# A change to a kernel

A Trainium2 kernel in raw Bass. Each change is traced through the code before it is run; then its result is given, and at the end why.

## The inputs

From the reference program:

~~~python
D_MODEL = 1024
BATCH = 1
SEQ = 2048
DEPTH = 1
POOL_WINDOWS = (2, 4, 8, 16)
POOL_GROUPS = 4
POOL_GROUP_DIM = D_MODEL // 8
POOL_WIDTH = POOL_GROUPS * POOL_GROUP_DIM
HEAD_DIM = 64
ATT_PATTERNS = ((128, 1), (512, 4), (2048, 16))
HEADS_PER_GROUP = 4
N_ATT_HEADS = HEADS_PER_GROUP * len(ATT_PATTERNS)
ATT_WIDTH = N_ATT_HEADS * HEAD_DIM
ATT_OUT_WIDTH = HEADS_PER_GROUP * HEAD_DIM
ALIBI_MAX_BIAS = 8.0
ATT_BLOCK = 128
IN_WIDTH = POOL_WIDTH + 3 * ATT_WIDTH + 2 * D_MODEL
N_EXPERT_GROUPS = 4
EXPERTS_PER_GROUP = 8
N_EXPERTS = N_EXPERT_GROUPS * EXPERTS_PER_GROUP
EXPERT_TOPK = 2
D_EXPERT = D_MODEL // 2
MOE_BLOCK = 128
RMS_EPS = 1e-6
kernel_name = 'hybrid_pool_dilated_attn_hmoe_block'
_drawn_inputs = setup_inputs
def setup_inputs(seed: int = 0) -> dict:
    key = jax.random.key(seed)
    ks = jax.random.split(key, 24)
    f32 = jnp.float32
    L, D = DEPTH, D_MODEL
    def nrm(k, shape, scale):
        return jax.random.normal(k, shape, f32) * scale
    return {
        'x': nrm(ks[0], (BATCH, SEQ, D), 1.0),
        'c': nrm(ks[1], (BATCH, D), 1.0),
        'w_ada': nrm(ks[2], (L, D, 6 * D), 0.5 * D ** -0.5),
        'b_ada': nrm(ks[3], (L, 6 * D), 0.02),
        'g_pre_mix': 1.0 + nrm(ks[4], (L, D), 0.02),
        'g_post_mix': 1.0 + nrm(ks[5], (L, D), 0.02),
        'g_pre_ffn': 1.0 + nrm(ks[6], (L, D), 0.02),
        'g_post_ffn': 1.0 + nrm(ks[7], (L, D), 0.02),
        'w_in': nrm(ks[8], (L, D, IN_WIDTH), D ** -0.5),
        'w_pool_group': nrm(ks[9], (L, POOL_GROUPS, POOL_GROUP_DIM, POOL_GROUP_DIM), POOL_GROUP_DIM ** -0.5),
        'pool_scale': 1.0 + nrm(ks[10], (L, POOL_WIDTH), 0.02),
        'w_branch_pool': nrm(ks[11], (L, POOL_WIDTH, D), POOL_WIDTH ** -0.5),
        'w_branch_att': nrm(ks[12], (L, ATT_OUT_WIDTH, D), ATT_OUT_WIDTH ** -0.5),
        'w_out': nrm(ks[13], (L, D, D), D ** -0.5),
        'w_group_router': nrm(ks[14], (L, D, N_EXPERT_GROUPS), D ** -0.5),
        'b_group_router': nrm(ks[15], (L, N_EXPERT_GROUPS), 0.01),
        'w_expert_router': nrm(ks[16], (L, D, N_EXPERTS), D ** -0.5),
        'b_expert_router': nrm(ks[17], (L, N_EXPERTS), 0.01),
        'w_exp_gate': nrm(ks[18], (L, N_EXPERTS, D, D_EXPERT), D ** -0.5),
        'w_exp_up': nrm(ks[19], (L, N_EXPERTS, D, D_EXPERT), D ** -0.5),
        'w_exp_down': nrm(ks[20], (L, N_EXPERTS, D_EXPERT, D), D_EXPERT ** -0.5),
    }
def setup_inputs(seed=0):
    import zlib
    import numpy as np
    out = dict(_drawn_inputs(seed))
    spreads = {}
    factors = {'g_post_ffn': 8.0, 'b_group_router': 4.119, 'b_expert_router': 3.374}
    for name, (base, spread) in spreads.items():
        noise = np.random.default_rng([zlib.crc32(name.encode()), seed]).standard_normal(out[name].shape)
        drawn = base * np.exp(spread * noise) if base else spread * noise
        out[name] = jnp.asarray(drawn.astype(out[name].dtype))
    for name, factor in factors.items():
        out[name] = (out[name] * factor).astype(out[name].dtype)
    return out
~~~

## The kernel

This version passes the check below. Parts that the changes do not touch are left out, as marked.

~~~python
from contextlib import ExitStack
import concourse.bass as bass
from concourse import mybir
P = 128
D = 1024
SEQ = 2048
KD = D // P
TILES = SEQ // P
TG = SEQ // 512
POOL_WINDOWS = (2, 4, 8, 16)
POOL_TILES = len(POOL_WINDOWS)
HEADS = 12
HPG = 4
DILATIONS = (1, 4, 16)
PAIRS_OF_GROUP = HPG // 2
IN_TILES = (4 * P + 3 * HEADS * 64 + 2 * D) // P
Q_TILE, K_TILE, V_TILE, GATE_TILE = 4, 10, 16, 22
EG, EPG = 4, 8
NE = EG * EPG
DE = 512
KE = DE // P
NB = 64
SUM_TILES = 20
NR = EG + NE
ADA_PAIR, ROW_PAIR, CUT_PAIR, ZERO_PAIR = 2, 11, 12, 14
KP_MIX = POOL_TILES + 2
EARLY_K = 5
CUT, CUT_RAW = 512, 4
EPS = 1e-6
# ... lines 30 to 35 left out
ds = bass.ds
class Chain:
    def __init__(self, eng, sem):
        self.eng, self.sem, self.at, self.n = eng, sem, 0, 0
    def link(self, ins):
        self.n += 1
        ins.then_inc(self.sem, 1)
        self.eng.wait_ge(self.sem, self.at + self.n)
    def turn(self, at):
        self.at, self.n = at, 0
class Scope:
    def __init__(self, nc, ctx, name):
        self.nc, self.ctx, self.name, self.sems = nc, ctx, name, []
        ctx.callback(self.clear)
    def sb(self, name, shape, dt=F32):
        return self.ctx.enter_context(self.nc.sbuf_tensor(f"{self.name}_{name}", shape, dt))
    def ps(self, name, shape, dt=F32):
        return self.ctx.enter_context(self.nc.psum_tensor(f"{self.name}_{name}", shape, dt))
    def sem(self, name):
        self.sems.append(self.nc.alloc_semaphore(f"{self.name}_{name}"))
        return self.sems[-1]
# ... lines 57 to 222 stand in the diff
        s = Scope(nc, ctx, "proj")
        w_rest = s.sb("w_rest", [P, 4 * D])
        cut = s.sb("cut", [P, 2, CUT])
        cut_loaded = [s.sem(f"cut_loaded{i}") for i in range(CUT_RAW)]
        cut_hi_ready, cut_lo_ready, cut_stored = (s.sem(n) for n in ("cut_hi_ready", "cut_lo_ready", "cut_stored"))
        ones = s.sb("ones", [P, 1])
        rest_loaded, rest_used, ones_ready, bias_loaded, row_summed, row_added, gain_loaded, mod_ready, mod_stored, zeroed, sum_zeroed = (
            s.sem(n) for n in ("rest_loaded", "rest_used", "ones_ready", "bias_loaded", "row_summed", "row_added", "gain_loaded",
                               "mod_ready", "mod_stored", "zeroed", "sum_zeroed"))
        raw = s.sb("raw", [P, 2, KD, P])
        w_hi = s.sb("w_hi", [P, 2, KD, P], F32R)
        w_lo = s.sb("w_lo", [P, 2, KD, P], F32R)
        out = s.sb("out", [P, 2, SEQ])
        sums = s.sb("sums", [P, 2, SEQ])
        inv = s.sb("inv", [P, 16])
        psum = s.ps("psum", [P, 2, TG, 512])
        loaded = [s.sem(f"loaded{i}") for i in range(2)]
        hi_ready = [s.sem(f"hi_ready{i}") for i in range(2)]
        lo_ready = [s.sem(f"lo_ready{i}") for i in range(2)]
        summed = [s.sem(f"summed{i}") for i in range(2)]
        taken = [s.sem(f"taken{i}") for i in range(2)]
        tile_done = [s.sem(f"tile_done{i}") for i in range(2)]
# ... lines 245 to 250 stand in the diff
        mod_row = w_rest[0:1, :]
# ... lines 252 to 257 stand in the diff
                return w_branch_pool[0, ds(t * P, P), cols]
            return w_branch_att[0, ds((t - POOL_TILES) * P, P), cols] if t < KP_MIX else w_out[0, ds((t - KP_MIX) * P, P), cols]
        def later_cut(n, part):
            t, cols = n * CUT // D, ds(n * CUT % D, CUT)
            return branch_cut[part, ds(t * P, P), cols] if t < KP_MIX else out_cut[part, ds((t - KP_MIX) * P, P), cols]
        def later_of(j):
            return [n for n in range(4 * (j - CUT_PAIR), 4 * (j - CUT_PAIR) + 4) if 0 <= n < LATER]
        def later_raw(n):
            return w_rest[:, ds((n % CUT_RAW) * CUT, CUT)]
        with nc.Block() as block:
            @block.sync
            def _(sp):
                def load(j, u):
                    sp.dma_start(raw[:, u, :, :], w_in[0, :, ds((2 * j + u) * P, P)].rearrange("(k p) f -> p k f", p=P)
                                 ).then_inc(loaded[u], 16)
                def store(j, u):
                    sp.wait_ge(tile_done[u], j + 1)
                    sp.dma_start(proj[ds((2 * j + u) * P, P), :], out[:, u, :]).then_inc(stored[u], 16)
                def load_later(n):
# ... lines 277 to 291 stand in the diff
                        sp.wait_ge(rest_used, j - ADA_PAIR + 1)
                        sp.dma_start(w_rest[:, :], ada[:, j - ADA_PAIR, 2 * D:6 * D]).then_inc(rest_loaded, 16)
                    if j == ADA_PAIR + KD:
                        sp.wait_ge(rest_used, KD + 1)
                        sp.dma_start(mod_row, b_ada[0:1, 2 * D:6 * D]).then_inc(bias_loaded, 16)
                    if j == ROW_PAIR:
                        sp.wait_ge(row_added, 8)
                        for n, g in enumerate(gains):
                            sp.dma_start(gain_of(n), g[0:1, :]).then_inc(gain_loaded, 16)
                    if j == CUT_PAIR:
                        sp.wait_ge(mod_ready, 3)
                        sp.dma_start(mod_dram, mod_row).then_inc(mod_stored, 16)
# ... lines 304 to 308 left out
                    if j >= ZERO_PAIR:
                        for n in range(4 * (j - ZERO_PAIR), 4 * (j - ZERO_PAIR) + 4):
                            sp.dma_start(y_sum[ds(n * P, P), :], zero).then_inc(sum_zeroed, 16)
                for u in range(2):
                    store(PAIRS - 1, u)
                for u in range(2):
                    sp.wait_ge(stored[u], 16 * PAIRS)
                sp.wait_ge(sum_zeroed, 16 * SUM_TILES)
# ... lines 317 to 327 stand in the diff
                            act.wait_ge(cut_stored, 32 * n)
                        nc.scalar.activation(cut[:, 0, :].bitcast(F32R), later_raw(n), ACT.Copy).then_inc(cut_hi_ready, 1)
                        act.wait_ge(cut_lo_ready, n + 1)
                        for part in range(2):
# ... lines 332 to 337 stand in the diff
                        pool.tensor_tensor(w_lo[:, u, :, :], raw[:, u, :, :], w_hi[:, u, :, :], ALU.subtract
                                           ).then_inc(lo_ready[u], 1)
                    for n in later_of(j):
                        pool.wait_ge(cut_hi_ready, n + 1)
                        pool.tensor_tensor(cut[:, 1, :].bitcast(F32R), later_raw(n), cut[:, 0, :], ALU.subtract).then_inc(cut_lo_ready, 1)
            @block.tensor
# ... lines 344 to 362 stand in the diff
                for n in range(8):
                    if n < TG:
                        pe.wait_ge(taken[0], TG * ROW_PAIR + n + 1)
                    else:
                        pe.wait_ge(row_added, n - TG + 1)
                    pe.matmul(psum[0:1, 0, n % TG, :], ones[:, :], acc[:, ds(n * 512, 512)], start=True, stop=True).then_inc(row_summed, 1)
                pe.wait_ge(row_added, 8)
                with pe.Fori(ROW_PAIR, PAIRS) as j:
                    pair_of_tiles(j)
            @block.vector
            def _(dve):
                chain = Chain(dve, steps)
                dve.memset(ones[:, :], 1.0).then_inc(ones_ready, 1)
                for u in range(2):
                    dve.sem_inc(taken[u], TG)
# ... lines 378 to 383 stand in the diff
                    for tg in range(TG):
                        dve.wait_ge(summed[u], TG * j + TG + tg + 1)
                        ins = dve.tensor_copy(view[:, ds(tg * per, per), :],
                                              psum[:, u, tg, :].rearrange("p (m r) -> p m r", r=dilation))
                        ins.then_inc(taken[u], 1)
                for j in range(POOL_TILES // 2):
                    for u in range(2):
# ... lines 391 to 394 left out
                        dve.wait_ge(taken[u], TG * (j + 2))
                        chan = out[:, u, :]
                        reach, now = 1, chan
                        while reach < window:
                            new = sums[:, reach.bit_length() % 2, :]
# ... lines 400 to 403 left out
                        chain.link(dve.tensor_tensor(now[:, :head], now[:, :head], inv[:, :head], ALU.mult))
                        chain.link(dve.tensor_tensor(chan[:, :head], now[:, :head], chan[:, :head], ALU.subtract))
# ... lines 406 to 408 left out
                first = POOL_TILES // 2
                dve.memset(acc, 0.0).then_inc(rest_used, 1)
                for j in range(first, PAIRS):
# ... lines 412 to 414 left out
                    for u in range(2):
                        dve.wait_ge(stored[u], 16 * j)
                        take(j, u, DILATIONS[(j - first) % len(DILATIONS)] if j < FIRST_GATE else 1)
                        dve.wait_ge(taken[u], TG * j + 2 * TG)
                        dve.sem_inc(tile_done[u], 1)
                        k = j - ADA_PAIR
                        if u == 0 and 0 <= k < KD:
                            dve.wait_ge(rest_loaded, 16 * k + 16)
                            dve.wait_ge(rest_used, k + 1)
                            dve.scalar_tensor_tensor(out=acc, in0=w_rest[:, :], scalar=act_c[:, k:k + 1], in1=acc,
                                                     op0=ALU.mult, op1=ALU.add).then_inc(rest_used, 1)
# ... lines 426 to 431 left out
                    if j == ROW_PAIR - 1:
                        dve.wait_ge(bias_loaded, 16)
                        for n in range(8):
                            cols = ds(n * 512, 512)
# ... lines 436 to 444 left out
            def _(pool):
                pool.memset(ident[:, :], 0.0).then_inc(zeroed, 1)
                pool.wait_ge(zeroed, 1)
                pool.affine_select(out=ident[:, :], in_=ident[:, :], compare_op=ALU.not_equal, fill=1.0,
                                   base=0, pattern=[[-1, P]], channel_multiplier=1).then_inc(ready, 1)
                pool.wait_ge(ready, 1)
ROW = 66
MASKED = 1e38
def attend(nc, proj, ident, att, branch_cut, w_pool_group, pool_scale, wb_hi, wb_lo, wg, scale, pooled,
           w_group_router, w_expert_router, b_group_router, b_expert_router, wr, rbias):
    units = []
    for g, dilation in enumerate(DILATIONS):
        blocks_of_residue = TILES // dilation
        width = P if blocks_of_residue == 1 else 2 * P
        step = 512 // width
# ... lines 460 to 468 left out
    with ExitStack() as ctx:
# ... lines 470 to 474 left out
        bias = s.sb("bias", [P, 2, 2, 3 * 2 * P])
# ... lines 476 to 484 left out
        loaded = [s.sem(f"loaded{i}") for i in range(2)]
# ... lines 486 to 491 left out
        turned, copied = (turned0, turned1), (copied0, copied1)
# ... lines 493 to 509 left out
        with nc.Block() as block:
            @block.sync
            def _(sp):
                def load(q):
                    g, pair = divmod(q, PAIRS_OF_GROUP)
                    if q >= 2:
                        sp.wait_ge(scored, last_of[q - 2] + 1)
                        sp.wait_ge(turned1, turn_of[last_of[q - 2]] + 1)
                    for part, tile0 in enumerate((Q_TILE, K_TILE, V_TILE)):
                        sp.dma_start(qkv[:, q % 2, part, :], proj[ds((tile0 + 2 * g + pair) * P, P), :]
                                     ).then_inc((v_loaded if part == 2 else loaded)[q % 2], 16)
# ... lines 521 to 530 left out
                for n, (g, pair, b, step, width) in enumerate(units):
# ... lines 532 to 534 left out
                    rows = att[g].rearrange("(n i r) f -> r n i f", r=dilation, i=P)
# ... lines 536 to 547 left out
            def _(pool):
# ... lines 549 to 559 left out
                for m in range(4):
                    last = pool.tensor_copy(dist_own[:, ds(m * P, P)], own[:, P:2 * P])
# ... lines 562 to 598 left out
                def turn(index, tile):
                    for a in range(2):
                        if index:
                            pe.wait_ge(copied[a], index)
                        for m in range(4):
                            tr = pe.transpose(p_turn[:, a, ds(m * P, P)], tile(a, m), ident[:, :])
                        tr.then_inc(turned[a], 1)
# ... lines 606 to 703 left out
    w_hi, w_lo = (wo_hi[:, k, cols], wo_lo[:, k, cols]) if k < EARLY_K else (late_hi[:, k - EARLY_K, cols], late_lo[:, k - EARLY_K, cols])
    pe.matmul(bank, m_hi, w_hi, start=(k == 0), stop=False)
    pe.matmul(bank, m_hi, w_lo, start=False, stop=False)
    return pe.matmul(bank, m_lo, w_hi, start=False, stop=(k == KD - 1))
# ... lines 708 to 721 left out
        part = s.sb("part", [P, 2, 3, HPG])
# ... lines 723 to 726 left out
        psum = s.ps("psum", [P, 4, 512])
# ... lines 728 to 814 left out
            def _(pool):
                for k in range(EARLY_K):
                    pool.wait_ge(m_ready, 3 * k + 1)
                    for i, w in enumerate((wo_hi, wo_lo)):
                        pool.dma_start(w[:, k, :], out_cut[i, ds(k * P, P), :]).then_inc(out_loaded, 16)
                pool.wait_ge(y_summed, p_turn(UNITS - 1) + 1)
                for k in range(EARLY_K, KD):
                    for i, w in enumerate((w_hi, w_lo)):
                        pool.dma_start(w[:, k - EARLY_K, :], out_cut[i, ds(k * P, P), :]).then_inc(late_loaded[k - EARLY_K], 16)
# ... lines 824 to 833 left out
                def turn(p):
                    pe.wait_ge(o_ready, p + 1)
                    if p >= 2:
                        pe.wait_ge(o_lo_ready, p - 1)
                    for k in range(KA):
                        for i in range(2):
                            tr = pe.transpose(y[:, 1, ds((p % 2) * 512 + (2 * k + i) * P, P)], o[:, p % 2, i, ds(k * P, P)], ident[:, :])
                    tr.then_inc(o_turned, 1)
# ... lines 842 to 883 left out
                def high(p):
                    act.wait_ge(o_turned, p + 1)
                    nc.scalar.activation(o_tokens(o_hi, p), o_bank(p), ACT.Copy).then_inc(o_hi_ready, 1)
# ... lines 887 to 990 left out
        xt = s.sb("xt", [P, 2, D])
        sq = s.sb("sq", [P, D])
# ... lines 993 to 995 left out
        eps = s.sb("eps", [P, 1])
        ms, root, rstd = s.sb("ms", [P, 4]), s.sb("root", [P, 4]), s.sb("rstd", [P, 4])
# ... lines 998 to 1000 left out
        x_loaded = [s.sem(f"x_loaded{i}") for i in range(2)]
# ... lines 1002 to 1018 left out
                def load_x(t):
                    if t >= 2:
                        sp.wait_ge(x1_ready, t - 1)
                    sp.dma_start(xt[:, t % 2, :], x[0, ds(t * P, P), :]).then_inc(x_loaded[t % 2], 16)
# ... lines 1023 to 1039 left out
                def squares(src, wait, col, squared, rooted, count):
                    act.wait_ge(*wait)
                    if count >= 2:
                        act.wait_ge(recips, 2 * (count - 2) + 1)
                    nc.scalar.activation(sq[:, :], src, ACT.Square, accum_out=ms[:, col:col + 1]).then_inc(squared, 1)
                    act.wait_ge(squared, count)
                    nc.scalar.activation(root[:, col:col + 1], ms[:, col:col + 1], ACT.Sqrt, scale=1.0 / D,
                                         bias=eps[:, 0:1]).then_inc(rooted, 1)
# ... lines 1048 to 1099 left out
                def turn(t):
                    pe.wait_ge(h_ready, t + 1)
                    if t >= 1:
                        pe.wait_ge(hT_ready, t)
                    for k in range(KD):
                        tr = pe.transpose(turned_h[:, ds(k * P, P)], h[:, t % 2, ds(k * P, P)], ident[:, :])
                    tr.then_inc(h_turned, 1)
# ... lines 1107 to 1163 left out
GU, PARTS = 8, 12
# ... lines 1165 to 1172 left out
        upper, ones = s.sb("upper", [P, P]), s.sb("ones", [P, P])
# ... lines 1174 to 1240 left out
            def _(sp):
                for g in range(PARTS):
                    load_part(sp, g, 0, raw_gu, raw_d, w_gate, w_up, w_down, first_loaded)
                sp.wait_ge(first_loaded, 16 * (2 * GU + KE))
# ... lines 1245 to 1355 left out
def experts(nc, table, slot_rows, slot_place, slot_share, ident, h_dram, raw_gu, raw_d, w_gate, w_up, w_down, y_sum, x1_dram):
    with ExitStack() as ctx:
# ... lines 1358 to 1371 left out
        hi_ready = [s.sem(f"hi_ready{g}") for g in range(PARTS)]
        lo_ready = [s.sem(f"lo_ready{g}") for g in range(PARTS)]
        used = [s.sem(f"used{g}") for g in range(PARTS)]
        gathered = [s.sem(f"gathered{i}") for i in range(2)]
        turned = [s.sem(f"turned{i}") for i in range(2)]
# ... lines 1377 to 1406 left out
        with nc.Block() as block:
            @block.sync
            def _(sp):
                def load(e, before):
                    for g in range(PARTS):
                        sp.wait_ge(lo_ready[g], before)
                        load_part(sp, g, e, raw_gu, raw_d, w_gate, w_up, w_down, part_loaded[g])
# ... lines 1414 to 1453 left out
                def turn(half, tiles, src, count):
                    pe.wait_ge(lo_taken[half], count)
                    for m in range(tiles):
                        tr = pe.transpose(p_turn[:, half, ds(m * P, P)], src(m), ident[:, :])
                    tr.then_inc(turned[half], 1)
# ... lines 1459 to 1462 left out
                def three(bank, x_hi, x_lo, w_hi, w_lo, first, last):
                    pe.matmul(bank, x_hi, w_hi, start=first, stop=False)
                    pe.matmul(bank, x_hi, w_lo, start=False, stop=False)
                    return pe.matmul(bank, x_lo, w_hi, start=False, stop=last)
# ... lines 1467 to 1509 left out
            def _(act):
# ... lines 1511 to 1517 left out
                def block_of(b, u):
# ... lines 1519 to 1540 left out
                    nc.scalar.activation(ys[:, u, :], p_y[:, :, :].rearrange("p a c -> p (a c)"), ACT.Copy,
                                         scale=slot_share[:, ds(b, 1)]).then_inc(y_ready, 1)
# ... lines 1543 to 1589 left out
def combine(nc, y_sum, x1_dram, gate_dram, raw_gu, raw_d, out):
    LATE = TILES - PARTS
    with ExitStack() as ctx:
# ... lines 1593 to 1595 left out
        sq = s.sb("sq", [P, 2, D])
        mod = s.sb("mod", [P, D])
        eps = s.sb("eps", [P, 1])
        ms, root, rstd = s.sb("ms", [P, TILES]), s.sb("root", [P, TILES]), s.sb("rstd", [P, TILES])
        y_loaded = [s.sem(f"y_loaded{t}") for t in range(TILES)]
        x_loaded = [s.sem(f"x_loaded{t}") for t in range(LATE)]
        mod_loaded, eps_ready, squared, rooted, recips, scaled, summed, stored = (s.sem(n) for n in (
            "mod_loaded", "eps_ready", "squared", "rooted", "recips", "scaled", "summed", "stored"))
        with nc.Block() as block:
            @block.gpsimd
            def _(pool):
                pool.memset(eps[:, :], EPS).then_inc(eps_ready, 1)
# ... lines 1608 to 1622 left out
            def _(act):
                act.wait_ge(eps_ready, 1)
                for t in range(TILES):
                    act.wait_ge(y_loaded[t], 16)
                    if t >= 2:
                        act.wait_ge(squared, t - 1)
                    nc.scalar.activation(sq[:, t % 2, :], y[:, t, :], ACT.Square, accum_out=ms[:, t:t + 1]).then_inc(squared, 1)
                    act.wait_ge(squared, t + 1)
                    nc.scalar.activation(root[:, t:t + 1], ms[:, t:t + 1], ACT.Sqrt, scale=1.0 / D,
                                         bias=eps[:, 0:1]).then_inc(rooted, 1)
            @block.vector
            def _(dve):
                def add(t):
                    dve.wait_ge(scaled, t + 1)
                    if t >= PARTS:
                        dve.wait_ge(x_loaded[t - PARTS], 16)
# ... lines 1639 to 1641 left out
                    dve.tensor_tensor(y[:, t, :], y[:, t, :], mixed, ALU.add).then_inc(summed, 1)
                dve.wait_ge(mod_loaded, 16)
                for t in range(TILES):
                    dve.wait_ge(rooted, t + 1)
                    dve.reciprocal(rstd[:, t:t + 1], root[:, t:t + 1]).then_inc(recips, 1)
                    dve.wait_ge(recips, t + 1)
                    dve.scalar_tensor_tensor(out=y[:, t, :], in0=y[:, t, :], scalar=rstd[:, t:t + 1],
                                             in1=mod[:, :], op0=ALU.mult, op1=ALU.mult).then_inc(scaled, 1)
                    add(t)
def build(nc, x, c, w_ada, b_ada, g_pre_mix, g_post_mix, g_pre_ffn, g_post_ffn, w_in, w_pool_group, pool_scale,
          w_branch_pool, w_branch_att, w_out, w_group_router, b_group_router, w_expert_router, b_expert_router,
# ... lines 1653 to 1655 left out
    mod_dram = dram("modulation", (1, 4 * D))
    proj = dram("projected", (IN_TILES * P, SEQ))
# ... lines 1658 to 1661 left out
    y_sum = dram("y_sum", (SUM_TILES * P, D))
    branch_cut = dram("branch_cut", (2, KP_MIX * P, D))
    out_cut = dram("out_cut", (2, D, D))
    with ExitStack() as ctx:
        def top(name, shape, dt=F32):
            return ctx.enter_context(nc.sbuf_tensor(name, shape, dt))
        ident = top("ident", [P, P])
        constants(nc, ident)
# ... lines 1670 to 1678 stand in the diff
        logits = top("logits", [P, TILES, NR])
        with ExitStack() as mixed:
            def mid(name, shape, dt=F32, side="left"):
                return mixed.enter_context(nc.sbuf_tensor(name, shape, dt, side=side))
            wb_hi, wb_lo = mid("wb_hi", [P, KP_MIX, D], F32R), mid("wb_lo", [P, KP_MIX, D], F32R)
            wg, scale = mid("wg", [P, POOL_TILES, P]), mid("pool_scale", [P, POOL_TILES])
            pooled = mid("pooled", [P, POOL_TILES, 512])
            wr, rbias = mid("wr", [P, KD, NR]), mid("rbias", [P, NR])
            attend(nc, proj, ident, att, branch_cut, w_pool_group, pool_scale, wb_hi, wb_lo, wg, scale, pooled,
                   w_group_router, w_expert_router, b_group_router, b_expert_router, wr, rbias)
            y = mixed.enter_context(nc.psum_tensor("y", [P, 2, D], F32))
            wo_hi, wo_lo = mid("wo_hi", [P, EARLY_K, D], F32R, "right"), mid("wo_lo", [P, EARLY_K, D], F32R, "right")
            z_hi, z_lo = mid("z_hi", [P, 2, POOL_TILES, 512], F32R, "right"), mid("z_lo", [P, 2, POOL_TILES, 512], F32R, "right")
            merge(nc, proj, att, ident, wb_hi, wb_lo, wg, scale, pooled, z_hi, z_lo, out_cut, wo_hi, wo_lo, merged, y)
            mix_out(nc, x, merged, pooled, z_hi, z_lo, wo_hi, wo_lo, wb_hi, wb_lo, y, mod_dram, ident, wr, rbias, x1_dram, h_dram, logits)
        raw_gu, raw_d = top("raw_gu", [P, GU, 2, 2, H2]), top("raw_d", [P, KE, D])
        route(nc, logits, table, slot_rows, slot_place, slot_share, raw_gu, raw_d, w_exp_gate, w_exp_up, w_exp_down)
        experts(nc, table, slot_rows, slot_place, slot_share, ident, h_dram, raw_gu, raw_d, w_exp_gate, w_exp_up, w_exp_down,
                y_sum, x1_dram)
        combine(nc, y_sum, x1_dram, mod_dram[0:1, ds(3 * D, D)], raw_gu, raw_d, out)
_INS = ["x", "c", "w_ada", "b_ada", "g_pre_mix", "g_post_mix", "g_pre_ffn", "g_post_ffn", "w_in", "w_pool_group",
        "pool_scale", "w_branch_pool", "w_branch_att", "w_out", "w_group_router", "b_group_router", "w_expert_router",
# ... lines 1701 to 1715 left out
~~~

## The check

Each version is built for the chip and then run in the instruction-level simulator with its race detector on. The run must end, and the outputs must be finite and agree with the reference within bounds. A version can fail by a data race, a semaphore race, a deadlock, NaN or inf, wrong values, a read of memory that it has not written, or a refusal by the build. The simulator fills memory that was never written with NaN and refuses most reads of bytes that still belong to an earlier tile. The race detector takes semaphore waits and drains, with what follows from them, as order. Queue order serves between TensorE's matmuls and transposes, except in the row-tile case below; on another engine it does not order a compute instruction's write after an earlier compute instruction's read, whatever the distance. It also counts as data races, when nothing orders them, two engines on one PSUM bank and 32-partition quadrant, reads included; two matmuls from different row tiles of one tiling mode into one bank and quadrant; and two Pool instructions in which different Q7 cores both read or both write the same 16 partitions, the cores being counted from each operand's start partition. A wait on an engine's compute instruction covers its earlier compute instructions. Most reads of SBUF or PSUM bytes last written under another tensor's name are refused, padding included.

## Change 1, to the kernel above

~~~diff
--- before.py
+++ after.py
@@ -57,166 +57,10 @@
     def clear(self):
         self.nc.clear_and_free_semaphores(self.sems)
         self.nc.all_engine_barrier()
-def normalise(nc, x, c, w_ada, b_ada, g_pre_mix, ident, act_c, h_hi, h_lo):
-    COLS, RING, XBUF, G = 2 * D, 3, 4, 2
-    GROUPS = TILES // G
-    with ExitStack() as ctx:
-        s = Scope(nc, ctx, "norm")
-        ccol, cexp = s.sb("ccol", [P, KD]), s.sb("cexp", [P, KD])
-        w_ring = s.sb("w_ring", [P, RING, COLS])
-        acc = s.sb("acc", [P, COLS])
-        ones = s.sb("ones", [P, 1])
-        rows = s.sb("rows", [3 * KD, P])
-        cols = s.sb("cols", [P, 3 * KD])
-        shift, scale = s.sb("shift", [P, KD]), s.sb("scale", [P, KD])
-        eps = s.sb("eps", [P, 1])
-        ms, root, rstd = s.sb("ms", [P, TILES]), s.sb("root", [P, TILES]), s.sb("rstd", [P, TILES])
-        xt = s.sb("xt", [P, XBUF, D])
-        sq = s.sb("sq", [P, D])
-        h = s.sb("h", [P, 2, KD, G * P])
-        psum = s.ps("psum", [P, 2, KD, G * P])
-        c_loaded, rows_loaded = s.sem("c_loaded"), s.sem("rows_loaded")
-        chunk_loaded = [s.sem(f"chunk_loaded{r}") for r in range(RING)]
-        x_loaded = [s.sem(f"x_loaded{i}") for i in range(XBUF)]
-        (exp_ready, acc_zero, chunk_used, set_up, cols_turned, mod_summed, mod_taken, steps, squared, rooted, recips,
-         scaled, turned, taken, h_ready, hi_ready, lo_ready, last_hi_ready) = (s.sem(n) for n in (
-             "exp_ready", "acc_zero", "chunk_used", "set_up", "cols_turned", "mod_summed", "mod_taken", "steps", "squared",
-             "rooted", "recips", "scaled", "turned", "taken", "h_ready", "hi_ready", "lo_ready", "last_hi_ready"))
-        w = w_ada[0].rearrange("(p k) n -> p k n", k=KD)
-        def group(t, g):
-            return t[:, :, ds(g * G * P, G * P)]
-        def half_of(t, part):
-            return t[:, ds(4 * part, 4), ds((GROUPS - 1) * G * P, G * P)]
-        with nc.Block() as block:
-            @block.sync
-            def _(sp):
-                def load_x(t):
-                    if t >= XBUF:
-                        sp.wait_ge(turned, t - XBUF + 1)
-                    sp.dma_start(xt[:, t % XBUF, :], x[0, ds(t * P, P), :]).then_inc(x_loaded[t % XBUF], 16)
-                sp.dma_start(ccol[:, :], c.rearrange("b (p k) -> (b p) k", k=KD)).then_inc(c_loaded, 16)
-                for k in range(KD):
-                    if k >= RING:
-                        sp.wait_ge(chunk_used, k - RING + 1)
-                    sp.dma_start(w_ring[:, k % RING, :], w[:, k, 0:COLS]).then_inc(chunk_loaded[k % RING], 16)
-                    if k == 0:
-                        sp.dma_start(rows[0:2 * KD, :], b_ada[0, 0:COLS].rearrange("(k p) -> k p", p=P)).then_inc(rows_loaded, 16)
-                        sp.dma_start(rows[2 * KD:3 * KD, :], g_pre_mix[0].rearrange("(k p) -> k p", p=P)).then_inc(rows_loaded, 16)
-                    if k % 2:
-                        load_x(k // 2)
-                for t in range(KD // 2, TILES):
-                    load_x(t)
-            @block.gpsimd
-            def _(pool):
-                pool.memset(eps[:, :], EPS).then_inc(set_up, 1)
-                pool.memset(ones[:, :], 1.0).then_inc(set_up, 1)
-                for g in range(GROUPS - 1):
-                    pool.wait_ge(h_ready, KD * (g + 1))
-                    pool.wait_ge(hi_ready, g + 1)
-                    pool.tensor_tensor(group(h_lo, g), h[:, g % 2, :, :], group(h_hi, g), ALU.subtract).then_inc(lo_ready, 1)
-            @block.scalar
-            def _(act):
-                def squares(t):
-                    act.wait_ge(x_loaded[t % XBUF], 16 * (t // XBUF + 1))
-                    if t:
-                        act.wait_ge(squared, t)
-                    nc.scalar.activation(sq[:, :], xt[:, t % XBUF, :], ACT.Square, accum_out=ms[:, t:t + 1]).then_inc(squared, 1)
-                def roots(t):
-                    act.wait_ge(squared, t + 1)
-                    nc.scalar.activation(root[:, t:t + 1], ms[:, t:t + 1], ACT.Sqrt, scale=1.0 / D,
-                                         bias=eps[:, 0:1]).then_inc(rooted, 1)
-                def high(g):
-                    act.wait_ge(h_ready, KD * (g + 1))
-                    nc.scalar.activation(group(h_hi, g), h[:, g % 2, :, :], ACT.Copy).then_inc(hi_ready, 1)
-                act.wait_ge(c_loaded, 16)
-                nc.scalar.activation(cexp[:, :], ccol[:, :], ACT.Exp, scale=-1.0).then_inc(exp_ready, 1)
-                act.wait_ge(set_up, 2)
-                squares(0)
-                for t in range(TILES):
-                    if t + 1 < TILES:
-                        squares(t + 1)
-                    roots(t)
-                    if t >= 5 and t % G:
-                        high(t // G - 2)
-                high(GROUPS - 2)
-                for part in range(2):
-                    act.wait_ge(h_ready, KD * (GROUPS - 1) + 4 * (part + 1))
-                    nc.scalar.activation(half_of(h_hi, part), h[:, (GROUPS - 1) % 2, ds(4 * part, 4), :], ACT.Copy).then_inc(last_hi_ready, 1)
-            @block.tensor
-            def _(pe):
-                pe.wait_ge(rows_loaded, 32)
-                pe.transpose(psum[:, 1, 0, 0:3 * KD], rows[:, :], ident[0:3 * KD, 0:3 * KD]).then_inc(cols_turned, 1)
-                pe.wait_ge(set_up, 2)
-                def turn(t):
-                    g, m = divmod(t, G)
-                    pe.wait_ge(scaled, t + 1)
-                    if g >= 2 and m == 0:
-                        pe.wait_ge(h_ready, KD * (g - 1))
-                    for k in range(KD):
-                        tr = pe.transpose(psum[:, g % 2, k, ds(m * P, P)], xt[:, t % XBUF, ds(k * P, P)], ident[:, :])
-                    tr.then_inc(turned, 1)
-                for t in range(G):
-                    turn(t)
-                pe.wait_ge(chunk_used, KD)
-                pe.wait_ge(mod_taken, 1)
-                for n in range(2 * KD):
-                    mm = pe.matmul(psum[:, 1, 0, n:n + 1], acc[:, ds(n * P, P)], ones[:, :], start=True, stop=True)
-                mm.then_inc(mod_summed, 1)
-                pe.wait_ge(mod_taken, 3)
-                for t in range(G, TILES):
-                    turn(t)
-            @block.vector
-            def _(dve):
-                chain = Chain(dve, steps)
-                dve.memset(acc[:, :], 0.0).then_inc(acc_zero, 1)
-                dve.wait_ge(exp_ready, 1)
-                chain.link(dve.tensor_scalar(cexp[:, :], cexp[:, :], 1.0, None, ALU.add))
-                chain.link(dve.reciprocal(cexp[:, :], cexp[:, :]))
-                chain.link(dve.tensor_tensor(act_c[:, :], cexp[:, :], ccol[:, :], ALU.mult))
-                dve.wait_ge(acc_zero, 1)
-                def scale_x(t):
-                    dve.wait_ge(rooted, t + 1)
-                    dve.reciprocal(rstd[:, t:t + 1], root[:, t:t + 1]).then_inc(recips, 1)
-                    dve.wait_ge(recips, t + 1)
-                    dve.wait_ge(x_loaded[t % XBUF], 16 * (t // XBUF + 1))
-                    dve.tensor_scalar(xt[:, t % XBUF, :], xt[:, t % XBUF, :], rstd[:, t:t + 1], None, ALU.mult).then_inc(scaled, 1)
-                for k in range(KD):
-                    dve.wait_ge(chunk_loaded[k % RING], 16 * (k // RING + 1))
-                    if k:
-                        dve.wait_ge(chunk_used, k)
-                    dve.scalar_tensor_tensor(out=acc[:, :], in0=w_ring[:, k % RING, :], scalar=act_c[:, k:k + 1], in1=acc[:, :],
-                                             op0=ALU.mult, op1=ALU.add).then_inc(chunk_used, 1)
-                    if k % 2 and k > 1:
-                        scale_x(k // 2 - 1)
-                dve.wait_ge(cols_turned, 1)
-                dve.tensor_copy(cols[:, :], psum[:, 1, 0, 0:3 * KD]).then_inc(mod_taken, 1)
-                dve.wait_ge(mod_summed, 1)
-                dve.wait_ge(mod_taken, 1)
-                dve.tensor_tensor(shift[:, :], psum[:, 1, 0, 0:KD], cols[:, 0:KD], ALU.add).then_inc(mod_taken, 1)
-                dve.tensor_tensor(scale[:, :], psum[:, 1, 0, KD:2 * KD], cols[:, KD:2 * KD], ALU.add).then_inc(mod_taken, 1)
-                dve.wait_ge(mod_taken, 3)
-                chain.link(dve.scalar_tensor_tensor(out=scale[:, :], in0=scale[:, :], scalar=1.0, in1=cols[:, 2 * KD:3 * KD],
-                                                    op0=ALU.add, op1=ALU.mult))
-                ahead = KD // 2 - 1
-                for g in range(GROUPS):
-                    if ahead < TILES:
-                        scale_x(ahead)
-                        ahead += 1
-                    dve.wait_ge(turned, G * (g + 1))
-                    if g >= 2:
-                        dve.wait_ge(lo_ready, g - 1)
-                    for k in range(KD):
-                        dve.tensor_scalar(h[:, g % 2, k, :], psum[:, g % 2, k, :], scale[:, k:k + 1], shift[:, k:k + 1], ALU.mult, ALU.add
-                                          ).then_inc(h_ready, 1)
-                    if ahead < TILES:
-                        scale_x(ahead)
-                        ahead += 1
-                for part in range(2):
-                    dve.wait_ge(last_hi_ready, part + 1)
-                    dve.tensor_tensor(half_of(h_lo, part), h[:, (GROUPS - 1) % 2, ds(4 * part, 4), :], half_of(h_hi, part),
-                                      ALU.subtract).then_inc(lo_ready, 1)
-def project(nc, w_in, w_ada, act_c, h_hi, h_lo, proj, b_ada, gains, mod_dram, y_sum, w_branch_pool, w_branch_att, w_out,
+def project(nc, x, c, g_pre_mix, ident, w_in, w_ada, h_hi, h_lo, proj, b_ada, gains, mod_dram, y_sum, w_branch_pool, w_branch_att, w_out,
             branch_cut, out_cut):
+    COLS, RING, XBUF, G = 2 * D, 3, 8, 2
+    GROUPS, QUARTERS, WIDE = TILES // G, 4, G * P
     FIRST_GATE = GATE_TILE // 2
     assert IN_TILES // 2 - FIRST_GATE == KD
     with ExitStack() as ctx:
@@ -245,6 +89,18 @@
         stored = [s.sem(f"stored{i}") for i in range(2)]
         steps = s.sem("steps")
         acc = sums[:, :, :].rearrange("p a t -> p (a t)")
+        act_c, ccol, cexp = s.sb("act_c", [P, KD]), s.sb("ccol", [P, KD]), s.sb("cexp", [P, KD])
+        ada_rows, ada_cols = s.sb("rows", [3 * KD, P]), s.sb("cols", [P, 3 * KD])
+        shift, scale = s.sb("shift", [P, KD]), s.sb("scale", [P, KD])
+        eps = s.sb("eps", [P, 1])
+        ms, root, rstd = s.sb("ms", [P, TILES]), s.sb("root", [P, TILES]), s.sb("rstd", [P, TILES])
+        c_loaded, rows_loaded = s.sem("c_loaded"), s.sem("rows_loaded")
+        chunk_loaded = [s.sem(f"chunk_loaded{r}") for r in range(RING)]
+        x_loaded = [s.sem(f"x_loaded{i}") for i in range(XBUF)]
+        (exp_ready, acc_zero, chunk_used, eps_ready, cols_turned, mod_summed, mod_taken, squared, rooted, recips,
+         even_scaled, odd_scaled, turned, h_ready, h_hi_ready, h_lo_ready) = (s.sem(n) for n in (
+             "exp_ready", "acc_zero", "chunk_used", "eps_ready", "cols_turned", "mod_summed", "mod_taken", "squared",
+             "rooted", "recips", "even_scaled", "odd_scaled", "turned", "h_ready", "h_hi_ready", "h_lo_ready"))
         PAIRS = IN_TILES // 2
         LATER = (KP_MIX + KD) * D // CUT
         assert LATER <= 4 * (PAIRS - CUT_PAIR) and SUM_TILES == 4 * (PAIRS - ZERO_PAIR) and ADA_PAIR + KD < ROW_PAIR
@@ -252,6 +108,24 @@
         zero = w_rest[:, ds(2 * D, D)]
         mod_of = lambda m: w_rest[0:1, ds(m * D, D)]
         gain_of = lambda m: acc[0:1, ds(m * D, D)]
+        mod_acc = sums[:, 0, :]
+        mod_cols = psum[:, 0, 2, 0:2 * KD]
+        bias_cols = psum[:, 0, 3, 0:3 * KD]
+        sq = cut[:, :, :].rearrange("p a f -> p (a f)")
+        def chunk(k):
+            r = k % RING
+            return w_rest[:, ds(r * COLS, COLS)] if r < 2 else sums[:, 1, :]
+        def x_tile(t):
+            i = t % XBUF
+            return out[:, i // 2, ds(i % 2 * D, D)] if i < 4 else w_rest[:, ds((i - 4) * D, D)]
+        def x_landed(eng, t):
+            eng.wait_ge(x_loaded[t % XBUF], 16 * (t // XBUF + 1))
+        def h_of(g):
+            return sums[:, g % 2, :].rearrange("p (k c) -> p k c", c=WIDE)
+        def group(t, g):
+            return t[:, :, ds(g * WIDE, WIDE)]
+        def turn_bank(step):
+            return psum[:, 1, 2 + step % 2, :].rearrange("p (k c) -> p k c", c=WIDE)
         def later_rows(n):
             t, cols = n * CUT // D, ds(n * CUT % D, CUT)
             if t < POOL_TILES:
@@ -277,15 +151,34 @@
                     if n >= CUT_RAW:
                         sp.wait_ge(cut_lo_ready, n - CUT_RAW + 1)
                     sp.dma_start(later_raw(n), later_rows(n)).then_inc(cut_loaded[n % CUT_RAW], 16)
-                for u in range(2):
-                    load(0, u)
+                def load_x(t):
+                    sp.dma_start(x_tile(t), x[0, ds(t * P, P), :]).then_inc(x_loaded[t % XBUF], 16)
+                ada = w_ada[0].rearrange("(p k) n -> p k n", k=KD)
+                sp.dma_start(ccol[:, :], c.rearrange("b (p k) -> (b p) k", k=KD)).then_inc(c_loaded, 16)
+                for k in range(KD):
+                    if k >= RING:
+                        sp.wait_ge(chunk_used, k - RING + 1)
+                    sp.dma_start(chunk(k), ada[:, k, 0:COLS]).then_inc(chunk_loaded[k % RING], 16)
+                    if k == 0:
+                        sp.dma_start(ada_rows[0:2 * KD, :], b_ada[0, 0:COLS].rearrange("(k p) -> k p", p=P)).then_inc(rows_loaded, 16)
+                        sp.dma_start(ada_rows[2 * KD:3 * KD, :], g_pre_mix[0].rearrange("(k p) -> k p", p=P)).then_inc(rows_loaded, 16)
+                load_x(0)
+                load_x(1)
+                load(0, 0)
+                load_x(2)
+                load_x(3)
+                load(0, 1)
+                sp.wait_ge(chunk_used, KD)
+                for t in range(4, TILES):
+                    if t >= XBUF:
+                        sp.wait_ge(turned, QUARTERS * ((t - XBUF) // G + 1))
+                    load_x(t)
                 def pair_of_tiles(j):
                     for u in range(2):
                         sp.wait_ge(lo_ready[u], j)
                         load(j, u)
                     for u in range(2):
                         store(j - 1, u)
-                ada = w_ada[0].rearrange("(p k) n -> p k n", k=KD)
                 for j in range(1, PAIRS):
                     pair_of_tiles(j)
                     if 0 <= j - ADA_PAIR < KD:
@@ -317,11 +210,38 @@
                 sp.wait_ge(cut_stored, 32 * LATER)
             @block.scalar
             def _(act):
-                for j in range(PAIRS):
+                def weight_high(j, u):
+                    act.wait_ge(loaded[u], 16 * j + 16)
+                    act.wait_ge(summed[u], TG * j + TG)
+                    nc.scalar.activation(w_hi[:, u, :, :], raw[:, u, :, :], ACT.Copy).then_inc(hi_ready[u], 1)
+                def mean_square(t):
+                    x_landed(act, t)
+                    if t:
+                        act.wait_ge(squared, t)
+                    nc.scalar.activation(sq, x_tile(t), ACT.Square, accum_out=ms[:, t:t + 1]).then_inc(squared, 1)
+                    act.wait_ge(squared, t + 1)
+                    nc.scalar.activation(root[:, t:t + 1], ms[:, t:t + 1], ACT.Sqrt, scale=1.0 / D,
+                                         bias=eps[:, 0:1]).then_inc(rooted, 1)
+                act.wait_ge(c_loaded, 16)
+                nc.scalar.activation(cexp[:, :], ccol[:, :], ACT.Exp, scale=-1.0).then_inc(exp_ready, 1)
+                act.wait_ge(eps_ready, 1)
+                for u in range(2):
+                    mean_square(2 * u)
+                    mean_square(2 * u + 1)
+                    weight_high(0, u)
+                for g in range(GROUPS):
+                    if g + 2 < GROUPS:
+                        for t in range(2 * g + 4, 2 * g + 6):
+                            mean_square(t)
+                    act.wait_ge(h_ready, QUARTERS * (g + 1))
+                    nc.scalar.activation(group(h_hi, g), h_of(g), ACT.Copy).then_inc(h_hi_ready, 1)
+                    if g + 2 < GROUPS:
+                        t = 2 * g + 5
+                        act.wait_ge(recips, t + 1)
+                        nc.scalar.activation(x_tile(t), x_tile(t), ACT.Copy, scale=rstd[:, t:t + 1]).then_inc(odd_scaled, 1)
+                for j in range(1, PAIRS):
                     for u in range(2):
-                        act.wait_ge(loaded[u], 16 * j + 16)
-                        act.wait_ge(summed[u], TG * j + TG)
-                        nc.scalar.activation(w_hi[:, u, :, :], raw[:, u, :, :], ACT.Copy).then_inc(hi_ready[u], 1)
+                        weight_high(j, u)
                     for n in later_of(j):
                         act.wait_ge(cut_loaded[n % CUT_RAW], 16 * (n // CUT_RAW + 1))
                         if n:
@@ -332,6 +252,7 @@
                             act.dma_start(later_cut(n, part), cut[:, part, :]).then_inc(cut_stored, 16)
             @block.gpsimd
             def _(pool):
+                pool.memset(eps[:, :], EPS).then_inc(eps_ready, 1)
                 for j in range(PAIRS):
                     for u in range(2):
                         pool.wait_ge(hi_ready[u], j + 1)
@@ -344,19 +265,60 @@
             def _(pe):
                 for u in range(2):
                     pe.sem_inc(summed[u], TG)
+                def three(u, tg, k):
+                    tok = ds(tg * 512, 512)
+                    bank = psum[:, u, tg, :]
+                    pe.matmul(bank, w_hi[:, u, k, :], h_hi[:, k, tok], start=(k == 0), stop=False)
+                    pe.matmul(bank, w_hi[:, u, k, :], h_lo[:, k, tok], start=False, stop=False)
+                    return pe.matmul(bank, w_lo[:, u, k, :], h_hi[:, k, tok], start=False, stop=(k == KD - 1))
                 def pair_of_tiles(j):
                     for u in range(2):
                         pe.wait_ge(lo_ready[u], j + 1)
                         for tg in range(TG):
                             pe.wait_ge(taken[u], TG * j + tg + 1)
                             for k in range(KD):
-                                tok = ds(tg * 512, 512)
-                                bank = psum[:, u, tg, :]
-                                pe.matmul(bank, w_hi[:, u, k, :], h_hi[:, k, tok], start=(k == 0), stop=False)
-                                pe.matmul(bank, w_hi[:, u, k, :], h_lo[:, k, tok], start=False, stop=False)
-                                mm = pe.matmul(bank, w_lo[:, u, k, :], h_hi[:, k, tok], start=False, stop=(k == KD - 1))
+                                mm = three(u, tg, k)
                             mm.then_inc(summed[u], 1)
-                with pe.Fori(0, ROW_PAIR) as j:
+                def turn(step):
+                    g, q = divmod(step, QUARTERS)
+                    if q == 0:
+                        pe.wait_ge(even_scaled, 4 if g < 2 else g + 3)
+                        if g >= 2:
+                            pe.wait_ge(odd_scaled, g - 1)
+                    if step >= 2:
+                        pe.wait_ge(h_ready, step - 1)
+                    for k in range(2):
+                        for m in range(G):
+                            tr = pe.transpose(turn_bank(step)[:, k, ds(m * P, P)], x_tile(G * g + m)[:, ds((2 * q + k) * P, P)],
+                                              ident[:, :])
+                    tr.then_inc(turned, 1)
+                def first_pair(u, tg, first, last):
+                    pe.wait_ge(lo_ready[u], 1)
+                    pe.wait_ge(h_lo_ready, 2 * tg + 2)
+                    for k in range(KD):
+                        mm = three(u, tg, k)
+                        for step in range(first + (last - first) * k // KD, first + (last - first) * (k + 1) // KD):
+                            turn(step)
+                    mm.then_inc(summed[u], 1)
+                pe.wait_ge(rows_loaded, 32)
+                pe.transpose(bias_cols, ada_rows[:, :], ident[0:3 * KD, 0:3 * KD]).then_inc(cols_turned, 1)
+                pe.wait_ge(ones_ready, 1)
+                pe.wait_ge(chunk_used, KD)
+                for n in range(2 * KD):
+                    mm = pe.matmul(mod_cols[:, n:n + 1], mod_acc[:, ds(n * P, P)], ones[:, :], start=True, stop=True)
+                mm.then_inc(mod_summed, 1)
+                for step in range(10):
+                    turn(step)
+                first_pair(0, 0, 10, 14)
+                first_pair(1, 0, 14, 18)
+                first_pair(0, 1, 18, 22)
+                first_pair(1, 1, 22, 26)
+                first_pair(0, 2, 26, 32)
+                first_pair(0, 3, 32, 32)
+                pe.wait_ge(h_ready, QUARTERS * GROUPS)
+                first_pair(1, 2, 32, 32)
+                first_pair(1, 3, 32, 32)
+                with pe.Fori(1, ROW_PAIR) as j:
                     pair_of_tiles(j)
                 pe.wait_ge(ones_ready, 1)
                 pe.wait_ge(rest_used, KD + 1)
@@ -378,6 +340,58 @@
                 for t in range(15):
                     last = dve.memset(inv[:, t:t + 1], 1.0 / (t + 1))
                 chain.link(last)
+                dve.memset(mod_acc, 0.0).then_inc(acc_zero, 1)
+                dve.wait_ge(exp_ready, 1)
+                chain.link(dve.tensor_scalar(cexp[:, :], cexp[:, :], 1.0, None, ALU.add))
+                chain.link(dve.reciprocal(cexp[:, :], cexp[:, :]))
+                chain.link(dve.tensor_tensor(act_c[:, :], cexp[:, :], ccol[:, :], ALU.mult))
+                dve.wait_ge(acc_zero, 1)
+                for k in range(KD):
+                    dve.wait_ge(chunk_loaded[k % RING], 16 * (k // RING + 1))
+                    if k:
+                        dve.wait_ge(chunk_used, k)
+                    dve.scalar_tensor_tensor(out=mod_acc, in0=chunk(k), scalar=act_c[:, k:k + 1], in1=mod_acc,
+                                             op0=ALU.mult, op1=ALU.add).then_inc(chunk_used, 1)
+                def reciprocal(t):
+                    dve.wait_ge(rooted, t + 1)
+                    dve.reciprocal(rstd[:, t:t + 1], root[:, t:t + 1]).then_inc(recips, 1)
+                def scale_x(t):
+                    dve.wait_ge(recips, t + 1)
+                    x_landed(dve, t)
+                    dve.tensor_scalar(x_tile(t), x_tile(t), rstd[:, t:t + 1], None, ALU.mult).then_inc(even_scaled, 1)
+                def h_low(g):
+                    dve.wait_ge(h_hi_ready, g + 1)
+                    dve.tensor_tensor(group(h_lo, g), h_of(g), group(h_hi, g), ALU.subtract).then_inc(h_lo_ready, 1)
+                dve.wait_ge(cols_turned, 1)
+                dve.tensor_copy(ada_cols[:, :], bias_cols).then_inc(mod_taken, 1)
+                for t in range(4):
+                    reciprocal(t)
+                    scale_x(t)
+                dve.wait_ge(mod_summed, 1)
+                dve.wait_ge(mod_taken, 1)
+                dve.tensor_tensor(shift[:, :], mod_cols[:, 0:KD], ada_cols[:, 0:KD], ALU.add).then_inc(mod_taken, 1)
+                dve.tensor_tensor(scale[:, :], mod_cols[:, KD:2 * KD], ada_cols[:, KD:2 * KD], ALU.add).then_inc(mod_taken, 1)
+                dve.wait_ge(mod_taken, 3)
+                chain.link(dve.scalar_tensor_tensor(out=scale[:, :], in0=scale[:, :], scalar=1.0, in1=ada_cols[:, 2 * KD:3 * KD],
+                                                    op0=ALU.add, op1=ALU.mult))
+                for g in range(GROUPS):
+                    if g >= 2:
+                        dve.wait_ge(h_lo_ready, g - 1)
+                    for q in range(QUARTERS):
+                        step = QUARTERS * g + q
+                        dve.wait_ge(turned, step + 1)
+                        for n in range(2):
+                            k = 2 * q + n
+                            ins = dve.tensor_scalar(h_of(g)[:, k, :], turn_bank(step)[:, n, :], scale[:, k:k + 1], shift[:, k:k + 1],
+                                                    ALU.mult, ALU.add)
+                        ins.then_inc(h_ready, 1)
+                    if g + 2 < GROUPS:
+                        reciprocal(2 * g + 4)
+                        reciprocal(2 * g + 5)
+                        scale_x(2 * g + 4)
+                    if g:
+                        h_low(g - 1)
+                h_low(GROUPS - 1)
                 def take(j, u, dilation):
                     view = out[:, u, :].rearrange("p (r m) -> p m r", r=dilation)
                     per = 512 // dilation
@@ -1670,9 +1684,7 @@
         with ExitStack() as mixer:
             h_hi = mixer.enter_context(nc.sbuf_tensor("h_hi", [P, KD, SEQ], F32R))
             h_lo = mixer.enter_context(nc.sbuf_tensor("h_lo", [P, KD, SEQ], F32R))
-            act_c = mixer.enter_context(nc.sbuf_tensor("act_c", [P, KD], F32))
-            normalise(nc, x, c, w_ada, b_ada, g_pre_mix, ident, act_c, h_hi, h_lo)
-            project(nc, w_in, w_ada, act_c, h_hi, h_lo, proj, b_ada, (g_post_mix, g_pre_ffn, g_post_ffn), mod_dram, y_sum, w_branch_pool,
+            project(nc, x, c, g_pre_mix, ident, w_in, w_ada, h_hi, h_lo, proj, b_ada, (g_post_mix, g_pre_ffn, g_post_ffn), mod_dram, y_sum, w_branch_pool,
                     w_branch_att, w_out, branch_cut, out_cut)
         table, slot_rows = top("table", [1, 4, NB + 1], I32), top("slot_rows", [P, NB + 2], I32)
         slot_place, slot_share = top("slot_place", [P, NB], I32), top("slot_share", [P, NB])
~~~

### Trace

1. The hunks, in order.
 - `normalise` is removed. `project` takes `x, c, g_pre_mix, ident`, with RING=3, XBUF=8, G=2.
 - New SBUF: `act_c, ccol, cexp, rows, cols, shift, scale, eps, ms, root, rstd`. New semaphores cover chunks, x tiles, h and scaling.
 - New views: `mod_acc`=sums[0]; `mod_cols`, `bias_cols` in psum u=0 banks 2 and 3; `sq`=cut; chunks in w_rest and sums[1]; x tiles in `out` and w_rest; h in sums; turn banks u=1 tg 2,3.
 - The SP, ACT, Pool, PE and DVE streams get prologues; their pair loops start at 1. `build` drops `act_c` and `normalise`.

2. Space. Largest addresses per partition: h_hi and h_lo 128 KiB; w_rest 16; cut 4; raw 8; w_hi 8; w_lo 8; out 16; sums 16. That is 204 KiB, or 208896 bytes. Small ones: ident 512, inv 64, ones 4, act_c/ccol/cexp 96, rows 512, cols 96, shift and scale 64, eps 4, ms/root/rstd 192; total 1544. The sum is 210440, against about 208 KiB. About 2.5 KiB remains; padding of 14 small tensors to 32 bytes costs under 400. PSUM is 8 banks in `psum`, and no other PSUM tensor is added. It fits.

3. SP head. Chunks 0,1,2 go to w_rest[0:2048], w_rest[2048:4096], sums[1]. Chunk 3 waits `chunk_used` 1, chunk 7 waits 5, and chunk 4 is the last user of slot 1. `load_x(0..3)` writes `out[:,0]` and `out[:,1]`, fresh memory. x 4..7 write w_rest after `chunk_used` 8, so chunks 6 (slot 0) and 7 (slot 1) are consumed. Tile 8 waits `turned` 4*(0+1)=4, tile 9 the same, tile 15 waits 4*(7//2+1)=16. Group 3 holds tiles 6 and 7, steps 12 to 15, so 16 matches. ACT and DVE reads of an old x tile precede its turning through the scaled waits: `odd_scaled` or `even_scaled`. The squares read of tile t precedes `rooted`, `recips`, scaling. Slot reuse is covered.

4. Scaled counts. `even_scaled` gets 4 from tiles 0..3, then one per g for tile 2g+4. Group g needs tile 2g, which is scaled at iteration g-2, so 4+(g-2)+1 = g+3. `odd_scaled` for tile 2g+1 is done at ACT iteration g-2, count g-1. Both match. For g=0,1 the wait is 4, which covers all four tiles.

5. Is any shared semaphore incremented ambiguously? x_loaded[i] for t and t+8: the second load follows `turned`, which follows scaling, hence the earlier wait. `stored` and `loaded` keep one transfer each in flight: load(1,u) waits lo_ready 1. `rows_loaded` takes two DMAs and waits 32, the full count. `chunk_loaded` reuse follows `chunk_used`. Each wait has one meaning.

6. PSUM before `mod_summed`. The bias transpose goes to u0 bank 3 and `mod_cols` to u0 bank 2, different banks. DVE copies bias after `cols_turned`; PE is then in bank 2 or banks u1 2,3. Does DVE's `mod_cols` read collide with `first_pair(0,2)`? DVE does it before any h; PE waits `h_lo_ready` 2*tg+2 = 6 there. Closed. Bank 3 of u0 likewise. The mod matmuls are start=True into separate columns with nothing accumulating, so clearing bits is harmless.
 Do mod matmuls, K=128 against a `[128,1]` operand, read all of `mod_acc`? Yes, after `chunk_used` 8. `ones` has `ones_ready`.

7. Does h overwrite `mod_acc` or sums[1] early? h_of(0) writes sums[0] after DVE waited `mod_summed`, closing the PE read. h_of(1) writes sums[1], whose last chunk is k=5, read by DVE; does a wait order that write after the read? DVE waited `chunk_used` 7 before k=7, and `turned` comes after `chunk_used` 8. Closed. h_of(2) waits `h_lo_ready` 1, which follows `h_hi_ready` 1. All DVE and ACT reads close.

8. Turn banks. step writes u1 bank 2+step%2, waiting `h_ready` step-1, so step-2 has been evacuated. Two DVE instructions per step carry one inc on the second; a wait covers the earlier one. PE writes the other bank while DVE reads. first_pair(1,0) and (1,1) use u1 banks 0,1; (1,2) and (1,3) come after `h_ready` 32. Transposes interleaved with an accumulating group clear bits only in their own bank. Closed.

9. Deadlock by hand. DVE at iteration g waits turned 4g+4, then reciprocals 2g+4 and 2g+5, scale, and h_low(g-1). PE: steps 0 to 9 before first_pair(0,0). Steps 8,9 are group 2: even_scaled 5, odd_scaled 1; also `h_ready` 8 at step 9. DVE g=0 needs turned 4, scales tile 4 after `rooted` 5. ACT iteration g=0 does mean_square(4),(5), waits h_ready 4, then copies, then odd 5 after recips 6. Fine. DVE g=1 then h_low(0): count 1. DVE g=2 waits h_lo_ready 1, then turned 9..12.
 first_pair(0,0) waits h_lo_ready 2, so h_low(1), which occurs in DVE iteration g=2 after turned 12! PE has issued only steps 0..9, turned 10, before that wait. Is there an earlier h_low(1)? The printed order is `if g: h_low(g - 1)` at the end of iteration g: iteration 1 gives h_low(0), iteration 2 gives h_low(1). Iteration 2 runs q=0..3, waiting turned 9, 10, 11, 12 first. Turned 11 needs step 10, which lies inside first_pair(0,0) after its k=1 matmuls.

10. Check against that: `first_pair` places `pe.wait_ge(h_lo_ready, 2 * tg + 2)` before any turn. With first=10,last=14 the turns come at k≥1. So PE waits for count 2, DVE at g=2,q=2 waits for turned 11. Can another increment raise h_lo_ready? Only h_low increments it; Pool does not, as its hunk shows only `eps` added. The semaphore starts at zero, and no sem_inc on it is printed. `turned` has one inc per turn step. 

11. Do the other engines free it? ACT at g=2 waits `h_ready` 12, and h_ready stands at 10 (group 2's q=0,1 done); ACT's own increments do not touch `h_lo_ready` or `turned`. SP waits `turned` 12 for tiles 10 and 11 (4*((10-8)//2+1)=8 for these; 12 belongs to tiles 12 and 13), then stops there. Pool waits nothing that feeds these. So PE holds at `h_lo_ready` 2 with value 1, DVE at `turned` 11 with value 10: a closed cycle on every schedule. A later first pair repeats the shape: first_pair(0,1) needs count 4, given after turned 20, with 18 issued.

12. Remaining places. `act_c` used later by `rest` sums stays in `project`'s scope. `sq`=cut is 1024 wide, matching D. The early `load(0,u)` targets fresh `raw`. The first-pair matmuls skip `taken` waits, into banks argued above. ADA `w_rest` reloads come after j=2, past the x tiles. None of these is a fault that precedes the cycle.

13. Weighing. No race, space refusal or unwritten read was found ahead of the prologue; the cycle between `first_pair(0, 0, 10, 14)` and the DVE's one-group-late `h_low(g - 1)` does not depend on timing. The forecast is a hang with PE and DVE waiting on each other.

Verdict before the run: it deadlocks (chance of passing: 3 in 100).

### Result

The version deadlocked.

~~~text
DeadlockException: Deadlock detected!
simulate(): machine quiescent with 60 timeline(s) still parked — deadlock:
  core 0 I-122: parked on SemWait { wait: SyncWait { sync_type: semaphore, id: 158, ant_name: Some("proj_turned"), wait_mode: sem_ge_imm, wait_value: Some(12), wait_reg: None }, receive_overhead_ns: 0 }
  core 0 I-1903: parked on SemWait { wait: SyncWait { sync_type: semaphore, id: 158, ant_name: Some("proj_turned"), wait_mode: sem_ge_imm, wait_value: Some(11), wait_reg: None }, receive_overhead_ns: 7 }
[cut]
~~~

## Trying a fix

Step 9 found it: `proj_turned` 11 is the vector wait at `g=2, q=2`, and 12 is step 11's load of tiles 12 and 13. The late `h_low(g - 1)` withholds `h_lo_ready` 2; subtracting each group in its own iteration releases it. The rest of the message is cut.

~~~diff
--- before.py
+++ after.py
@@ -390,7 +390,5 @@
                         reciprocal(2 * g + 5)
                         scale_x(2 * g + 4)
-                    if g:
-                        h_low(g - 1)
-                h_low(GROUPS - 1)
+                    h_low(g)
                 def take(j, u, dilation):
                     view = out[:, u, :].rearrange("p (r m) -> p m r", r=dilation)
~~~

`first_pair` at `tg` 0 to 3 now needs `turned` 8, 16, 24 and 32, against 10, 18, 26 and 32 already issued. `h_low(g)` needs the scalar copy of group `g`, which precedes that iteration's `recips` wait, so no new cycle appears. Eight increments remain, and the buffer wait still counts `h_low(g - 2)`. The main risk is a fault in code that the deadlock kept from running, or in left-out lines. Chance of passing: 84 in 100.

The patched version passed the check.

The pass confirms that the order of the subtractions closed the cycle and that no other fault shows in the simulator; the patched version was not run on a chip. It cures the fault with one patch. It gives up an overlap: the vector engine now waits for `h_hi_ready` of group `g` before starting group `g + 1`, where `h_low(g - 1)` let the scalar copy proceed beside the next group's evacuation.

## Why change 1 failed

Two engines deadlock when each waits for an increment that the other has queued behind its own wait. The cycle here follows from the printed program order of PE and DVE. A chip would hang as well, since its engines synchronize through semaphores in the same way. Before the change `normalise` finished ahead of `project`, so no turn stood behind a projection matmul's wait for `h_lo`.

The trace in hindsight. Steps 9 to 11 decided it, with the real cause. Step 1 is false: "their pair loops start at 1"; only ACT's and PE's loops changed that way, Pool keeps `range(PAIRS)`, and SP already began at 1. Step 3 is false: "chunk 4 is the last user of slot 1"; slot 1 holds chunks 1, 4 and 7, as the same step later uses. Step 11 is false in "SP waits `turned` 12 for tiles 10 and 11"; they need 8, and 12 belongs to tiles 12 and 13, as its parenthesis says. The repeat named there, at `first_pair(0, 1)`, is cured in the patched version too. Its pass also supports the space check and, in the simulator only, the race checks.

To carry over. When two engines' work is interleaved by hand, compare at each blocking wait the count already issued by that engine with the count the other engine needs before it reaches the awaited increment.
